# A change to a kernel

A Trainium2 kernel in Tile. Each change is traced through the code before it is run; then its result is given, and at the end why.

## The inputs

From the reference program:

~~~python
D_MODEL = 1024
BATCH = 1
SEQ = 2048
DEPTH = 1
CHUNK = 64
RWKV_HEADS = 16
RWKV_HEAD_DIM = 64
RWKV_WIDTH = RWKV_HEADS * RWKV_HEAD_DIM
DECAY_LORA = 64
ICLR_LORA = 64
S5_GROUPS = 32
S5_GROUP_DIM = 16
S5_WIDTH = S5_GROUPS * S5_GROUP_DIM
S5_STATE = 64
SHIFT_WIDTH = 3 * RWKV_WIDTH + DECAY_LORA + ICLR_LORA
IN_WIDTH = SHIFT_WIDTH + RWKV_WIDTH + 2 * S5_WIDTH + 2 * D_MODEL
SPLIT_POINTS = (SHIFT_WIDTH,
                SHIFT_WIDTH + RWKV_WIDTH,
                SHIFT_WIDTH + RWKV_WIDTH + S5_WIDTH,
                SHIFT_WIDTH + RWKV_WIDTH + 2 * S5_WIDTH,
                SHIFT_WIDTH + RWKV_WIDTH + 2 * S5_WIDTH + D_MODEL)
RWKV_SPLITS = (RWKV_WIDTH, 2 * RWKV_WIDTH, 3 * RWKV_WIDTH, 3 * RWKV_WIDTH + DECAY_LORA)
RMS_EPS = 1e-6
LNX_EPS = 64e-5
DT_MIN = 1e-3
DT_MAX = 1e-1
kernel_name = 'rwkv7_s5_gated_hybrid_block'
_first_inputs = setup_inputs
_narrow_inputs = setup_inputs
~~~

The reference program's inputs, by name, type and shape:

~~~text
x: float32 [1, 2048, 1024]
norm_g: float32 [1, 1024]
w_in: float32 [1, 1024, 7296]
mu_shift: float32 [1, 3200]
w0: float32 [1, 1024]
w_up: float32 [1, 64, 1024]
a0: float32 [1, 1024]
a_up: float32 [1, 64, 1024]
k_k: float32 [1, 1024]
k_a: float32 [1, 1024]
r_k: float32 [1, 16, 64]
lnx_g: float32 [1, 1024]
lnx_b: float32 [1, 1024]
lam_re: float32 [1, 32, 64]
lam_im: float32 [1, 32, 64]
log_dt: float32 [1, 32]
b_re: float32 [1, 32, 64, 16]
b_im: float32 [1, 32, 64, 16]
c_re: float32 [1, 32, 16, 64]
c_im: float32 [1, 32, 16, 64]
d_skip: float32 [1, 32, 16]
w_glu: float32 [1, 512, 1024]
b_glu: float32 [1, 1024]
p_a: float32 [1, 1024, 1024]
p_b: float32 [1, 512, 1024]
w_out: float32 [1, 1024, 1024]
final_g: float32 [1024]
~~~

## The kernel

This version passes the check below. Parts that the changes do not touch are left out, as marked.

~~~python
import math
from itertools import chain
from contextlib import ExitStack
import concourse.bass as bass
import concourse.tile as tile
from concourse import mybir
from concourse._compat import with_exitstack
from concourse.masks import make_identity
F32 = mybir.dt.float32
F32R = mybir.dt.float32r
AF = mybir.ActivationFunctionType
ALU = mybir.AluOpType
PSUM = bass.MemoryType.PSUM
DRAM = bass.MemoryType.DRAM
P = 128
T = 2048
D = 1024
NP = 8
TB = 512
NTB = T // TB
# ... lines 21 to 23 left out
GB = 4
# ... lines 25 to 99 left out
):
    nc = tc.nc
    pe, act, pool, sp = nc.tensor, nc.scalar, nc.gpsimd, nc.sync
# ... lines 103 to 106 left out
    w_in, w_glu, p_a, p_b, w_out = w_in[0], w_glu[0], p_a[0], p_b[0], w_out[0]
    const = ctx.enter_context(tc.tile_pool(name="const", bufs=1))
    wp = ctx.enter_context(tc.tile_pool(name="wp", bufs=2))
    psg = ctx.enter_context(tc.tile_pool(name="psg", bufs=2, space=PSUM))
    psm = ctx.enter_context(tc.tile_pool(name="psm", bufs=3, space=PSUM))
# ... lines 112 to 116 left out
    sb_d = [dtile(f"sb_d{i}", [D, TB]) for i in range(NTB)]
    ga_d = [dtile(f"ga_d{i}", [D, TB]) for i in range(NTB)]
    gb_d = [dtile(f"gb_d{i}", [512, TB]) for i in range(NTB)]
    pa_d = [dtile(f"pa_d{i}", [D, TB]) for i in range(NTB)]
# ... lines 121 to 127 left out
    ones = wp.tile([P, 4, P], F32, tag="raw", name="ones")[:, 0, :]
# ... lines 129 to 154 left out
        sp.dma_start(out=nrows, in_=norm_g[0].rearrange("(n p) -> n p", p=P))
        yield
        o = 0
        for src, n in ((mu_shift, 25), (w0, 8), (a0, 8), (k_k, 8), (k_a, 8), (r_k, 8), (lnx_g, 8), (lnx_b, 8), (d_skip, 4), (b_glu, 8)):
# ... lines 159 to 186 left out
    def dma_w(src, nk, name, alt=False):
        raws = []
        for a in range(0, nk, 4):
            if a and alt:
                raw = hp.tile([P, 4, P], F32, tag="xa", name=f"raw_{name}_{a}")
            else:
                raw = wp.tile([P, 4, P], F32, tag="raw", name=f"raw_{name}_{a}")
# ... lines 194 to 196 left out
    rest_ = []
    def split_later(hi, lo, src):
        act.copy(hi, src)
        rest_.append(lambda: dve.tensor_tensor(out=lo, in0=src, in1=hi.bitcast(F32), op=ALU.subtract))
    def split_w(raw, name, later=False):
        hi = wp.tile([P, 4, P], F32R, tag="whi", bufs=3, name=f"whi_{name}")
        lo = wp.tile([P, 4, P], F32R, tag="wlo", bufs=3, name=f"wlo_{name}")
        (split_later if later else split)(hi, lo, raw)
        return hi, lo
    def load_w(src, nk, name):
        return [split_w(raw, f"{name}_{i}") for i, raw in enumerate(dma_w(src, nk, name))]
    def gemm_g(ps, w, xs, nk, n=2):
        xhi, xlo = xs
        for k in range(nk):
            hi, lo = w[k // 4]
# ... lines 212 to 216 left out
    def gemm(ps, w, xs, nk):
        for _ in gemm_g(ps, w, xs, nk):
            pass
    def split(hi, lo, src, scale=None):
        if scale is None:
            act.copy(hi, src)
            dve.tensor_tensor(out=lo, in0=src, in1=hi.bitcast(F32), op=ALU.subtract)
        else:
            act.activation(out=hi, in_=src, func=AF.Copy, scale=scale)
            dve.scalar_tensor_tensor(out=lo, in0=src, scalar=scale, in1=hi.bitcast(F32), op0=ALU.mult, op1=ALU.subtract)
    phr = ctx.enter_context(ExitStack())
    hp = phr.enter_context(tc.tile_pool(name="hp", bufs=2, side="right"))
    phz = ctx.enter_context(ExitStack())
    zp = phz.enter_context(tc.tile_pool(name="zp", bufs=3, side="right"))
    gp = phz.enter_context(tc.tile_pool(name="gp", bufs=2, side="right"))
    ph1 = ExitStack()
    if True:
        one = ph1.enter_context(tc.tile_pool(name="one", bufs=1))
        phu = ExitStack()
        u1 = phu.enter_context(tc.tile_pool(name="u1", bufs=1, side="right"))
        sm = ph1.enter_context(tc.tile_pool(name="sm", bufs=3))
        pst = phu.enter_context(tc.tile_pool(name="pst", bufs=2, space=PSUM))
        pso = phu.enter_context(tc.tile_pool(name="pso", bufs=1, space=PSUM))
# ... lines 240 to 246 left out
        HS = (slice(0, 64), slice(64, 128))
        def drain(g):
            for _ in g:
                pass
# ... lines 251 to 260 left out
        H, XW, XA, Z, GT, U = {}, {}, {}, {}, {}, {}
# ... lines 262 to 264 left out
        def rstd(ss):
            dve.tensor_tensor(out=ss[:, 0:1], in0=ss[:, 0:1], in1=ss[:, 1:2], op=ALU.add)
            dve.tensor_scalar(out=ss[:, 0:1], in0=ss[:, 0:1], scalar1=1.0 / D, scalar2=1e-6, op0=ALU.mult, op1=ALU.add)
            pool.tensor_tensor(out=ss[:, 0:1], in0=ss[:, 0:1], in1=mhalf, op=ALU.pow)
        def turn(tb, j, q, xq):
# ... lines 270 to 273 left out
            for i in range(4):
                k = 4 * q + i
                hi, lo = hhi[:, k, j * P:(j + 1) * P], hlo[:, k, j * P:(j + 1) * P]
# ... lines 277 to 280 left out
        def phase_a_early(tb, first):
# ... lines 282 to 287 left out
            def front(j):
                ss = sss[j] = sm.tile([P, 2], F32, tag="ss", name=f"ss_{tb}_{j}")
# ... lines 290 to 305 left out
            for j in range(NJ):
                if j == 2:
                    first.split(1)
                    drain(par)
# ... lines 310 to 321 left out
        def load_x(tb, j, q):
            if tb < NTB and j < TB // P:
                t0 = tb * TB + j * P
# ... lines 325 to 330 left out
        SS = {}
        def square(tb, j, q):
# ... lines 333 to 335 left out
                SS[tb, j] = sm.tile([P, 2], F32, tag="ss", name=f"ss_{tb}_{j}")
            ss = SS[tb, j]
# ... lines 338 to 340 left out
        def phase_a_second(tb):
            new_h(tb)
            def front(j):
                if j < TB // P:
                    for q in range(2):
                        ss = square(tb, j, q)
                    rstd(ss)
                    return ss
            ss = front(0)
            yield
            for j in range(TB // P):
# ... lines 352 to 357 left out
                ss = front(j + 1)
                yield
        def phase_a_late(tb):
# ... lines 361 to 368 left out
            for j in range(TB // P):
                nxt = (tb, j + 1) if j + 1 < TB // P else (tb + 1 if tb > 1 else NTB, 0)
                ss = square(tb, j, 1)
# ... lines 372 to 381 left out
        def shift(ps, dst, ci):
            act.activation(out=dst, in_=ps, func=AF.Copy, scale=omm(ci))
            def rest():
                dve.scalar_tensor_tensor(out=dst[:, 1:TB], in0=ps[:, 0:TB - 1], scalar=mu(ci), in1=dst[:, 1:TB], op0=ALU.mult, op1=ALU.add)
                dve.scalar_tensor_tensor(out=dst[:, 0:1], in0=carry[:, ci:ci + 1], scalar=mu(ci), in1=dst[:, 0:1], op0=ALU.mult, op1=ALU.add)
                act.copy(carry[:, ci:ci + 1], ps[:, TB - 1:TB])
# ... lines 388 to 396 left out
        def settle():
            for _ in range(len(rest_)):
                rest_.pop(0)()
        class Job:
# ... lines 401 to 410 left out
            def split(self, i):
                self.dma()
                while len(self.w) <= i:
                    self.w.append(split_w(self.raws[len(self.w)], f"{self.name}_{len(self.w)}", True))
            def run(self):
# ... lines 416 to 418 left out
                for a in range(2):
                    self.split(a)
                    hi, lo = self.w[a]
# ... lines 422 to 442 left out
        def stream(js):
            js = list(js)
# ... lines 445 to 449 left out
            for i, j in enumerate(js):
                nxt = js[i + 1] if i + 1 < len(js) else None
# ... lines 452 to 478 left out
        def with_bg(js, g, gap, end=True):
# ... lines 480 to 489 left out
        def lora(tbs):
            def fin(tb, ps):
                zl = gp.tile([P, TB], F32, tag="sq", name=f"zl{tb}")
# ... lines 493 to 495 left out
                def more():
# ... lines 497 to 520 left out
        def extra(kind, i, tbs):
            c0 = base[kind] + i * P
            def fin(tb, ps):
                nm = f"{kind}{i}_{tb}"
                t = gp.tile([P, TB], F32, tag="sq", name="ex" + nm)
                if kind == "gb" or kind == "ga":
                    act.activation(out=t, in_=ps, func=AF.Tanh, scale=0.5)
                    def rest():
                        GA.add((kind, i, tb))
                        dve.scalar_tensor_tensor(out=t, in0=t, scalar=1.0, in1=ps, op0=ALU.add, op1=ALU.mult)
                        pool.dma_start(out=(gb_d if kind == "gb" else ga_d)[tb][i * P:(i + 1) * P, :], in_=t)
# ... lines 532 to 542 left out
        def load_ya(tb):
# ... lines 544 to 547 left out
            for k in range(9):
                while k < 8 and (k, tb) not in YA:
                    yield
                if k < 8:
                    raws.append(gp.tile([P, TB], F32, tag="xh", name=f"yraw{tb}_{k}"))
# ... lines 553 to 596 left out
        def prep1(p, tb):
# ... lines 598 to 605 left out
            th = u1.tile([P, TB], F32, tag="tha", name="tha" + n)
# ... lines 607 to 614 left out
            sq = gp.tile([P, TB], F32, tag="sq", name="sq" + n)
            kh = u1.tile([P, TB], F32, tag="kh", name="kh" + n)
            act.activation(out=kh, in_=th, func=AF.Identity, bias=col(49, p, pd), scale=col(41, p, pd))
            yield
            act.activation(out=sq, in_=k, func=AF.Square, scale=col(41, p))
            dve.tensor_tensor_scan(out=g, data0=smask.rearrange("p c t -> p (c t)"), data1=g, initial=0.0, op0=ALU.mult, op1=ALU.add)
            yield
            dve.scalar_tensor_tensor(out=th, in0=th, scalar=1.0, in1=k, op0=ALU.add, op1=ALU.mult)
# ... lines 623 to 625 left out
            act.activation(out=en, in_=g, func=AF.Exp, scale=-1.0)
            yield
            pss = psm.tile([P, TB], F32, tag="m", name="pss" + n)
            for c in range(NC // 2):
                pe.matmul(pss[:, 2 * c:2 * c + 2], sq[:, c * P:(c + 1) * P], onec, start=True, stop=True)
            dve.tensor_tensor(out=kh, in0=k, in1=kh, op=ALU.mult)
# ... lines 632 to 640 left out
            dve.tensor_tensor(out=bk[:, :, 1, :], in0=c3(kh), in1=c3(en), op=ALU.mult)
            dve.scalar_tensor_tensor(out=kh, in0=r, scalar=col(57, p), in1=kh, op0=ALU.mult, op1=ALU.mult)
            yield
            dve.scalar_tensor_tensor(out=bk[:, :, 0, :], in0=c3(th), scalar=col(41, p, pd2), in1=c3(en), op0=ALU.mult, op1=ALU.mult)
# ... lines 645 to 649 left out
            dve.scalar_tensor_tensor(out=ar[:, :, 1:C], in0=c3(k)[:, :, 1:C], scalar=col(49, p, pd2), in1=c3(eg)[:, :, 0:C - 1], op0=ALU.mult, op1=ALU.mult)
            dve.tensor_scalar(out=ar[:, :, 0:1], in0=c3(k)[:, :, 0:1], scalar1=col(49, p, pd2), scalar2=None, op0=ALU.mult)
            yield
            pool.tensor_tensor(out=ar[:, :, C:2 * C], in0=c3(r), in1=c3(eg), op=ALU.mult)
# ... lines 654 to 663 left out
        def post1b(p, tb):
            n = f"_{p}_{tb}"
            u = U[p, tb]
            sq = u1.tile([P, TB], F32, tag="ysq", name="ysq" + n)
            act.activation(out=sq, in_=u["y"], func=AF.Square)
            u["ysq"] = sq
            gt = GT[p, tb] = gp.tile([P, TB], F32, tag="gt", bufs=1, name="gt" + n)
            sp.dma_start(out=gt, in_=ga_d[tb][p * P:(p + 1) * P, :])
        def bcast2(dst, src):
            for h in range(2):
                sp.dma_start(out=dst[HS[h]], in_=src[h].partition_broadcast(64))
        def sums(a, b, i):
# ... lines 676 to 686 left out
            if b:
                sp.dma_start(out=sd[0:2, :], in_=rows[0:2, :])
            if a:
                sp.dma_start(out=sd[2:4, :], in_=rows[32:34, :])
            if b:
                cmp_ = sm.tile([P, 8], F32, tag="cmp", name=f"cmp{i}")
                sp.dma_start(out=cmp_, in_=sd[0:2].rearrange("r (a b) -> (r a) b", b=8))
# ... lines 694 to 697 left out
            if b:
                dve.tensor_scalar(out=cmp_, in0=cmp_, scalar1=1.0 / 64, scalar2=64e-5, op0=ALU.mult, op1=ALU.add)
                pool.tensor_tensor(out=cmp_, in0=cmp_, in1=mhalf.to_broadcast([P, 8]), op=ALU.pow)
                sp.dma_start(out=sd2.rearrange("r (a b) -> (r a) b", b=8), in_=cmp_)
# ... lines 702 to 704 left out
            if a:
                rkv_ = U[a]["rkv"] = rkb
                dve.tensor_tensor(out=rkv_, in0=rkb, in1=U[a]["v"], op=ALU.mult)
                DONE["v"] += 1
            yield
        def post2(p, tb):
            n = f"_{p}_{tb}"
            u = U.pop((p, tb))
            y = u["y"]
            dve.scalar_tensor_tensor(out=y, in0=y, scalar=col(65, p), in1=u["rs"], op0=ALU.mult, op1=ALU.mult)
            yield
            dve.scalar_tensor_tensor(out=y, in0=u["rkv"], scalar=col(73, p), in1=y, op0=ALU.add, op1=ALU.add)
            yield
            gt = GT.pop((p, tb))
            dve.scalar_tensor_tensor(out=gt, in0=y, scalar=0.5, in1=gt, op0=ALU.mult, op1=ALU.mult)
            sp.dma_start(out=ya_d[tb][p * P:(p + 1) * P, :], in_=gt)
            YA.add((p, tb))
            yield
        am = amask.rearrange("p a t -> p (a t)").unsqueeze(1)
        def prep2(p, tb):
# ... lines 725 to 729 left out
            for c2 in range(NC // 4):
# ... lines 731 to 735 left out
                cs_ = slice(4 * c2, 4 * c2 + 4)
                for h in (1, 0):
                    for i in range(4):
                        c = 4 * c2 + i
                        act.activation(out=at[HS[h], c, 0, h, :], in_=pas[h][HS[h], i, 0:C], func=AF.Copy, scale=dd[HS[h], c:c + 1])
                    h = 1 - h
                    o_ = HS[1 - h]
                    dve.tensor_tensor(out=at[o_, cs_, 0, h, :], in0=pas[h][o_, :, 0:C], in1=am[o_, :, 0:C].to_broadcast([C, 4, C]), op=ALU.mult)
                    dve.tensor_tensor(out=at[:, cs_, 1, h, :], in0=pas[h][:, :, C:2 * C], in1=am[:, :, C:2 * C].to_broadcast([P, 4, C]), op=ALU.mult)
                if c2 == 1:
                    for h in range(2):
                        for b in range(2):
                            s0 = 64 * h + 32 * b
                            sp.dma_start(out=ld[h, b].rearrange("c s t -> s c t"), in_=at[s0:s0 + 32, :, 0, h, 32 * b:32 * b + 32])
# ... lines 750 to 752 left out
            for q in range(4):
                sp.dma_start(out=ix[32 * q:32 * q + 32], in_=ldf)
            bt = up.tile([P, NC, 2, C], F32, tag="BT", name="BT" + n)
            for c2 in range(NC // 4):
                pb = psm.tile([P, 4, P], F32, tag="m", name=f"pb{n}_{c2}")
                cs_ = slice(4 * c2, 4 * c2 + 4)
                for i in range(4):
                    pe.transpose(pb[:, i, :], bk[:, 4 * c2 + i, 0:2, :].rearrange("p a s -> p (a s)"), ident)
                act.copy(bt[:, cs_, 0, :], pb[:, :, 0:C])
                for h in range(2):
                    act.copy(bt[HS[1 - h], cs_, 1, :], pb[HS[h], :, C:2 * C])
# ... lines 764 to 776 left out
            rf = u1.tile([P, 8, 32], F32, tag="RF", name="RF" + n)
            tm = u1.tile([P, 8, 32], F32, tag="TM", name="TM" + n)
            pool.memset(rf, 0.0)
            for q in range(4):
                pool.memset(rf[32 * q:32 * q + 32].rearrange("p a t -> p (a t)")[:, q:q + 36 * 7 + 1:36], 1.0)
            yield
            def solve():
                for s in range(31):
                    na, nt = s // 4 + 1, 31 - s
                    raw_dve.tensor_tensor(
                        out=tm[:, 0:na, 0:nt], in0=rf[:, 0:na, s:s + 1].to_broadcast([P, na, nt]),
                        in1=ix[:, s:s + 1, s + 1:32].to_broadcast([P, na, nt]), op=ALU.mult)
                    yield
                    raw_dve.tensor_tensor(out=rf[:, 0:na, s + 1:32], in0=rf[:, 0:na, s + 1:32], in1=tm[:, 0:na, 0:nt], op=ALU.add)
# ... lines 791 to 797 left out
            assert next(dve.chain, 1) == 1
            rd = drx.tile([2, 2, NC, 8, 4, 32], F32, tag="rd", name="rd" + n)
            rdf = rd.rearrange("h b c a q t -> (h b c) a q t")
            for q in range(4):
                sp.dma_start(out=rdf[:, :, q, :], in_=rf[32 * q:32 * q + 32])
            r64 = up.tile([P, NC, C], F32, tag="R64", name="R64" + n)
            for h in range(2):
                for b in range(2):
                    s0 = 64 * h + 32 * b
                    sp.dma_start(out=r64[s0:s0 + 32, :, 32 * b:32 * b + 32], in_=rd[h, b].rearrange("c a q t -> (a q) c t"))
# ... lines 808 to 836 left out
        def scan(p, tb):
# ... lines 838 to 840 left out
            po = u["po"] = pso.tile([P, TB], F32, tag="o", name="po" + n)
            for c in range(NC):
# ... lines 843 to 849 left out
                for h in range(2):
                    act.activation(out=us[HS[h]], in_=cur[HS[h], HS[h]], func=AF.Copy, scale=dec[HS[h]])
# ... lines 852 to 858 left out
                dve.tensor_scalar(out=cur[0:64, 0:64], in0=pu[0:64, 0:C], scalar1=dd[0:64, c:c + 1], scalar2=None, op0=ALU.mult)
                act.activation(out=cur[64:128, 64:128], in_=pu[64:128, 0:C], func=AF.Copy, scale=dd[64:128, c:c + 1])
# ... lines 861 to 864 left out
                for h in range(2):
                    if c + 1 < NC:
                        nxt = su[HS[h], c + 1, HS[h]]
                    elif tb % 2 == 0:
                        nxt = U[p, tb + 1]["su"][HS[h], 0, HS[h]]
                    else:
                        nxt = ust[HS[h], p, :]
                    (raw_dve if h == 0 else dve).scalar_tensor_tensor(out=nxt, in0=pn[HS[h], 0:C], scalar=dec[HS[h]], in1=us[HS[h]], op0=ALU.mult, op1=ALU.add)
# ... lines 873 to 875 left out
        MU, AD, SU = ALU.mult, ALU.add, ALU.subtract
        S5 = {}
        def tt(o_, a, b, op):
            dve.tensor_tensor(out=o_, in0=a, in1=b, op=op)
        def ts(o_, a, s1, op0, s2=None, op1=None):
            if op1 is None:
                dve.tensor_scalar(out=o_, in0=a, scalar1=s1, scalar2=None, op0=op0)
            else:
                dve.tensor_scalar(out=o_, in0=a, scalar1=s1, scalar2=s2, op0=op0, op1=op1)
        def s5_setup():
            pages = {}
            def st(name, shape=None, tag=None):
                shape = shape or [P, G]
                n = math.prod(shape[1:])
                key = tag or "r"
                pg = pages.get(key)
                if pg is None or pg[1] + n > TB:
                    pg = pages[key] = [zp.tile([P, TB], F32, tag=key, bufs=4 if key == "v" else 3, name="s5_" + name), 0]
                t_ = pg[0][:, pg[1]:pg[1] + n]
                pg[1] += n
                if len(shape) == 2:
                    return t_
                return t_.rearrange("p (a b) -> p a b", b=shape[2]) if len(shape) == 3 else t_.rearrange("p (a b c) -> p a b c", b=shape[2], c=shape[3])
            lam = u1.tile([G, 2, 2, C], F32, tag="kh", name="lamrows")
            for i, s in enumerate((lam_re, lam_im)):
                for j in range(2):
                    sp.dma_start(out=lam[:, i, j, :], in_=s[0])
            dt = st("dt")
            sp.dma_start(out=dt, in_=log_dt[0].partition_broadcast(P))
# ... lines 905 to 907 left out
            for i, s in enumerate((c_re, c_im)):
                cr = st(f"cl{i}", [P, 4, C], "k")
                sp.dma_start(out=cr, in_=s[0].rearrange("(a g) h p -> (g h) a p", a=4))
                crs.append(cr)
# ... lines 912 to 915 left out
            sp.dma_start(out=dcol.rearrange("(h s) g -> s h g", s=SC)[0], in_=d_skip[0].rearrange("g h -> h g"))
# ... lines 917 to 919 left out
            for i, t_ in enumerate((lr, li)):
                ps = psm.tile([P, 512], F32, tag="m", name=f"lamps{i}")
                pe.transpose(ps[:, 0:G], lam[:, i].rearrange("g a p -> g (a p)"), ident[0:G, 0:G])
                dve.tensor_copy(t_, ps[:, 0:G])
# ... lines 924 to 931 left out
            def exp_(o_, i_):
# ... lines 933 to 935 left out
                if loads:
                    t_, h_, s = loads.pop(0)
                    sp.dma_start(out=t_[64 * h_:64 * h_ + 64], in_=s[0].rearrange("g p h -> p g h"))
# ... lines 939 to 942 left out
                if loads:
                    t_, h_, s = loads.pop(0)
                    sp.dma_start(out=t_[64 * h_:64 * h_ + 64], in_=s[0].rearrange("g p h -> p g h"))
                ts(o_, t2, 1.0 / math.factorial(8), MU)
                for i in range(7, 0, -1):
                    dve.scalar_tensor_tensor(out=o_, in0=o_, scalar=1.0 / math.factorial(i), in1=t2, op0=AD, op1=MU)
                    if i % 2:
                        yield
                ts(o_, o_, 1.0, AD)
# ... lines 952 to 954 left out
                tt(o_, o_, kif, MU)
# ... lines 956 to 969 left out
            act.activation(out=t1, in_=ang, func=AF.Sin, scale=0.5)
# ... lines 971 to 1060 left out
            for i, cr in enumerate(crs):
                for a in range(4):
                    ps = psm.tile([P, 512], F32, tag="m", name=f"cps{i}_{a}")
                    pe.transpose(ps[0:64, 0:P], cr[:, a, :], ident)
                    src = ps[0:64, 0:P].rearrange("p (g h) -> p g h", h=16)
                    gs = slice(8 * a, 8 * a + 8)
                    if i == 0:
                        act.copy(cst1[0:64, gs, :], src)
                        act.activation(out=cst2[64:128, gs, :], in_=src, func=AF.Copy, scale=-1.0)
                    else:
                        act.activation(out=cst1[64:128, gs, :], in_=src, func=AF.Copy, scale=-1.0)
                        act.activation(out=cst2[0:64, gs, :], in_=src, func=AF.Copy, scale=-1.0)
# ... lines 1073 to 1090 left out
        def s5_run(gm):
            ph2 = ExitStack()
            s1 = ph2.enter_context(tc.tile_pool(name="s5c", bufs=1))
            sa = ph2.enter_context(tc.tile_pool(name="s5a", bufs=2))
# ... lines 1095 to 1101 left out
            for t_ in pps_:
                dve.memset(t_[:, 0:1], 0.0)
            def tables_e(B):
                cw = s1.tile([P, 2, GB, NCH + 1], F32, tag="cw", name=f"cw{B}")
                gs = slice(GB * B, GB * B + GB)
# ... lines 1107 to 1110 left out
                while m < NCH:
                    lo, nw = cw[:, :, :, 1:m + 1], cw[:, :, :, m + 1:2 * m + 1]
# ... lines 1113 to 1116 left out
                    if m < 64:
                        tt(tmp[:, :, :, 0:m], lo, ei, MU)
                        yield
                        tt(nw, lo, er, MU)
                        yield
                    else:
                        for g in range(GB):
                            for dst, k in ((tmp[:, :, g, 0:m], 1), (nw[:, :, g], 0)):
                                act.activation(out=dst, in_=lo[:, :, g], func=AF.Copy, scale=p4[:, q, k, GB * B + g:GB * B + g + 1])
# ... lines 1126 to 1136 left out
            def spread(b):
                ce = CE[b] = sb.tile([P, 2, GB, NCH + 1], F32, tag="ce", name=f"ce{b}")
                for j in range(2):
                    sp.dma_start(out=ce[HS[j]], in_=CW[b // 2][HS[b % 2]])
            TM_ = {}
            def tables_m(b):
                gs = slice(GB * b, GB * b + GB)
                n = f"_{b}"
                shp = [P, GB, 16, SC]
                def pw(t_, lo_):
                    return t_[:, lo_:lo_ + SC, gs].rearrange("p s g -> p g s").unsqueeze(2).to_broadcast(shp)
                def cf(t_):
                    return t_[:, gs, :].unsqueeze(3).to_broadcast(shp)
# ... lines 1150 to 1159 left out
                sp.dma_start(out=ur_, in_=us_d[b // 2][r0:r0 + 64].rearrange("(g h) s c -> (h s) g c", h=16))
# ... lines 1161 to 1175 left out
                act.activation(out=m2[:, :, 64:128], in_=ps[:, :, 0:64], func=AF.Copy, scale=-1.0)
                ks = s1.tile([P, GB, 16], F32, tag="ks", name="ks" + n)
                tt(ks, kps, dsel[:, gs, :], AD)
# ... lines 1179 to 1184 left out
                for t in range(SC):
                    pe.matmul(tps[:, t], sel[:, t, :], ks, start=True, stop=True)
                yield
                act.copy(o2[0:64], o1[64:128])
                act.activation(out=o2[64:128], in_=o1[0:64], func=AF.Copy, scale=-1.0)
# ... lines 1190 to 1201 left out
            def middle(j):
                b, g = divmod(j, GB)
                ce = CE[b]
                px = PX.pop(j)
# ... lines 1206 to 1219 left out
            def tail(j):
# ... lines 1221 to 1225 left out
                ya_, yb_ = PX2.pop(j)
# ... lines 1227 to 1229 left out
            def gelu(j):
                b, g = divmod(2 * j, GB)
                yo = hp.tile([P, 2, NCH], F32, tag="xw", name=f"yo{j}")
                act.activation(out=yo, in_=PY.pop(j), func=AF.Gelu_apprx_tanh)
                r0 = 64 * (b % 2) + 16 * g
                if b >= NB - 2:
                    for i in range(2):
                        sp.dma_start(out=YR3[0][r0 + 16 * i:r0 + 16 * i + 16, :], in_=yo[:, i, 0:TB // SC])
                sp.dma_start(out=ys_d[b // 2][r0:r0 + 32].rearrange("(g h) s c -> (h s) g c", h=16), in_=yo)
            def until(g_, done, b):
                while b not in done:
                    next(g_)
            none = iter(())
# ... lines 1243 to 1245 left out
            while 0 not in TM_ or 0 not in CW:
# ... lines 1247 to 1251 left out
                for _ in range(2):
                    if 0 not in CW:
                        next(te)
                if 0 not in TM_:
                    next(tm)
                yield
            yield 1
            sb = phz.enter_context(tc.tile_pool(name="s5b", bufs=2, side="right"))
            psy = ph2.enter_context(tc.tile_pool(name="psy", bufs=2, space=PSUM))
            psk = ph2.enter_context(tc.tile_pool(name="psk", bufs=1, space=PSUM))
            spread(0)
            for i in range(6):
                next(tm, None)
                settle()
                next(gm, None)
            settle()
# ... lines 1268 to 1271 left out
            ys0 = load_ys(0, range(3))
            YR3.append(gp.tile([P, TB], F32, tag="gt", bufs=1, name="ysraw0_3"))
            for j in range(G + 3):
# ... lines 1275 to 1277 left out
                if g == 2 and b % 2 and b + 1 < NB:
                    drain(te)
                    spread(b + 1)
                mid = middle(j) if j < G else none
                for step in range(5):
                    next(mid, None)
# ... lines 1284 to 1289 left out
                    if step == 3:
                        if g == 0 and b + 1 < NB and b:
                            drain(tm)
# ... lines 1293 to 1295 left out
                    next(tm, None)
                    next(te, None)
                    settle()
                    if j >= YJ and step in (0, 4):
                        next(ys0, None)
# ... lines 1301 to 1303 left out
                    while credit >= 1 and LEFT[0] > KEEP:
                        credit -= 1
                        next(gm, None)
            while LEFT[0] > KEEP:
                next(gm)
            drain(ys0)
            ph2.close()
        units = [(p, tb) for half in range(2) for p in range(NP) for tb in (2 * half, 2 * half + 1)]
        NU = len(units)
        exs = [("ga", 0), ("u", 0), ("ga", 1), ("u", 1), ("u", 2), ("u", 3), ("ga", 2), ("gb", 0), ("gb", 1), ("ga", 3), ("gb", 2), ("gb", 3)]
        rest = [("ma", i) for i in range(8)] + [("mb", i) for i in range(8)]
        exs += rest[:1]
        rest = rest[1:]
        for q, m in zip(range(4, 8), (2, 3, 2, 3)):
            exs += [("ga", q)] + rest[:m]
            rest = rest[m:]
        exs += rest
        h0, h1 = (0, 1), (2, 3)
        jobs = []
        it = iter(exs)
        def take(n, tbs):
            return [extra(*next(it), tbs) for _ in range(n)]
# ... lines 1326 to 1332 left out
        it = iter(exs)
        e0 = [next(it) for _ in range(NE0)]
# ... lines 1335 to 1347 left out
        ph3 = ctx.enter_context(ExitStack())
        YS, YR3 = {}, []
        def load_ys(tb, ks):
            if tb not in YS:
                if tb:
                    YS[tb] = [e0.tile([P, 4, TB], F32R, tag="ys" + t_, name=f"ys{t_}{tb}") for t_ in ("hi", "lo")]
                else:
                    YS[tb] = [hp.tile([P, 8, TB], F32R, tag="h" + t_, name=f"ys{t_}{tb}") for t_ in ("hi", "lo")]
            hi, lo = YS[tb]
            for k in ks:
                if k == 3 and tb == 0:
                    raw = YR3[0]
                elif tb:
                    raw = e0.tile([P, TB], F32, tag="ysr", bufs=2, name=f"ysraw{tb}_{k}")
                else:
                    raw = gp.tile([P, TB], F32, tag="xh", name=f"ysraw{tb}_{k}")
                if k < 3 or tb:
                    sp.dma_start(out=raw.rearrange("p (s c) -> p s c", s=SC), in_=ys_d[k][:, :, tb * 64:(tb + 1) * 64])
                yield
                split(hi[:, k, :].rearrange("p (c s) -> p c s", s=SC), lo[:, k, :].rearrange("p (c s) -> p c s", s=SC), raw.rearrange("p (s c) -> p c s", s=SC))
                yield
        def load_4(src, name, i):
            pl, tag = ((e3, "raw"), (wp, "raw"), (hp, "xa"))[i]
            raw = pl.tile([P, 4, P], F32, tag=tag, bufs=2, name=f"raw_{name}")
            pool.dma_start(out=raw, in_=src.rearrange("(k p) c -> p k c", p=P))
            return raw
        WG = {}
        def load_glu(h, m, tb):
            if (h, m, tb) not in WG:
                c0 = 512 * (h - 1) + m * P
                WG[h, m, tb] = load_4(w_glu[:, c0:c0 + P], f"glu{h}{m}_{tb}", h % 2 if tb or m > 1 else 1 + (m + h) % 2)
            return WG[h, m, tb]
        with tc.manual_schedule():
# ... lines 1381 to 1383 left out
            while (0, 0, "v") not in Z:
                next(gm)
# ... lines 1386 to 1388 left out
            for _ in prep1(*units[0]):
                next(gm)
                next(gm)
            credit = 0.0
            none = iter(())
            for n in range(-1, NU + 1):
                credit = OFF if n == 0 else credit if n > NU - 2 else 0.0
                sc = scan(*units[n]) if 0 <= n < NU else none
                p2 = prep2(*units[n + 1]) if n + 1 < NU else none
                a = units[n + 2] if n + 2 < NU else None
                b = units[n - 1] if 1 <= n else None
                a2 = units[n + 1] if n + 1 < NU else None
                p1, sg = none, none
                q2 = post2(*b) if b else none
                if n == NU - 2:
                    setup = s5_setup()
                last = n == NU
                if last:
                    post1(*b)
                    post1b(*b)
                    for _ in setup:
                        settle()
                        next(gm)
                    phup.close()
                    s5, ready = s5_run(gm), None
                for slot in range(13 if last else 24):
                    if slot == 0 and b and not last:
                        post1(*b)
                    next(sc, None)
                    if slot == 1 and b and not last:
                        while ("ga", *b) not in GA:
                            next(gm)
                        post1b(*b)
                    if slot >= 1:
                        next(p2, None)
                    settle()
                    if slot == 3 and (a2 or b):
                        sg = sums(a2, b, f"{n}")
                    if slot in (3, 4, 6 if last else 7, 11):
                        next(sg, None)
                    if a and a[1] % 2 == 0:
                        if slot == 5:
                            lraw = lora_dma(a[0])
                        if slot == 9:
                            lora_w(a[0], a[1] // 2, lraw)
                    if slot == P1 and a:
                        while (*a, "v") not in Z:
                            next(gm)
                        p1 = prep1(*a)
                    next(p1, None)
                    if slot >= (10 if last else P2):
                        next(q2, None)
                    dve.catch_up(2)
                    if (n, slot) >= (NU - 2, 7):
                        for _ in range(2 * (n - NU) + 5):
                            next(setup, None)
                    if last and not ready:
                        ready = next(s5)
                    credit += T32 if last else T31 if n == NU - 1 else T30 if n == NU - 2 else PRO if n < 0 else 1 + DOUBLE.count(slot) - SKIP.count(slot)
                    while credit >= 1:
                        if next(gm, None):
                            break
                        credit -= 1
                drain(sc)
                drain(p2)
                drain(p1)
                drain(q2)
            while not ready:
                ready = next(s5)
            phu.close()
            drain(s5)
            ph1.close()
            e3 = ph3.enter_context(tc.tile_pool(name="e3", bufs=2))
            e0 = ph3.enter_context(tc.tile_pool(name="e0", bufs=1))
            ys0 = load_ys(0, (3,))
            next(ys0)
            for m in range(2):
                for h in (2, 1):
                    load_glu(h, m, 0)
            while next(gm, 0) != 0:
                settle()
            drain(ys0)
            phz.close()
    if True:
# ... lines 1473 to 1546 stand in the diff
_OUTS = [((1, 2048, 1024), 'float32')]
def kernel(**inputs):
    import numpy as _np
    import concourse.bacc as _bacc
    import concourse.tile as _tile
    from concourse import mybir as _mybir
    from concourse.bass_utils import run_bass_kernel_spmd as _run
    nc = _bacc.Bacc("TRN2", target_bir_lowering=False, num_devices=1)
    arrays, args = {}, []
    for name in _INS:
        a = _np.ascontiguousarray(inputs[name])
        arrays[f"in_{name}_dram"] = a
        args.append(nc.dram_tensor(f"in_{name}_dram", a.shape, _mybir.dt.from_np(a.dtype), kind="ExternalInput").ap())
    for i, (shape, dtype) in enumerate(_OUTS):
        dt = _mybir.dt.from_np(_np.dtype(dtype))
        args.append(nc.dram_tensor(f"out_{i}_dram", shape, dt, kind="ExternalOutput").ap())
    with _tile.TileContext(nc) as tc:
        tile_rwkv7_s5_block(tc, *args)
    r = _run(nc, [arrays], core_ids=[0])
    got = tuple(r.results[0][f"out_{i}_dram"] for i in range(len(_OUTS)))
    return got[0]
~~~

## The check

Each version is built for the chip and then run in the instruction-level simulator with its race detector on. The run must end, and the outputs must be finite and agree with the reference within bounds. A version can fail by a data race, a semaphore race, a deadlock, NaN or inf, wrong values, a read of memory that it has not written, or a refusal by the build. The simulator fills memory that was never written with NaN and refuses most reads of bytes that still belong to an earlier tile. Tile gives a tile its slot at its first write; tiles of one tag take their slots in the order in which the code first writes them, while other ready work may be reordered; a deadlock over slots is found when the kernel is built. The race detector takes semaphore waits and drains, with what follows from them, as order. Queue order serves between TensorE's matmuls and transposes, except in the row-tile case below; on another engine it does not order a compute instruction's write after an earlier compute instruction's read, whatever the distance. It also counts as data races, when nothing orders them, two engines on one PSUM bank and 32-partition quadrant, reads included; two matmuls from different row tiles of one tiling mode into one bank and quadrant; and two Pool instructions in which different Q7 cores both read or both write the same 16 partitions, the cores being counted from each operand's start partition. A wait on an engine's compute instruction covers its earlier compute instructions. Most reads of SBUF or PSUM bytes last written under another tensor's name are refused, padding included.

## Change 1, to the kernel above

~~~diff
--- before.py
+++ after.py
@@ -1473,74 +1473,194 @@
         e2 = ph3.enter_context(tc.tile_pool(name="e2", bufs=2))
         e1 = ph3.enter_context(tc.tile_pool(name="e1", bufs=1))
         pso = ph3.enter_context(tc.tile_pool(name="psout", bufs=1, space=PSUM))
-        for tb in range(NTB):
-            if tb:
-                drain(load_ys(tb, range(4)))
-            hi, lo = YS[tb]
-            gb = e1.tile([P, 4, TB], F32, tag="gbl", name=f"gbl{tb}")
-            sp.dma_start(out=gb, in_=gb_d[tb].rearrange("(k p) t -> p k t", p=P))
-            bhi = e1.tile([P, 4, TB], F32R, tag="ybhi", name=f"ybhi{tb}")
-            blo = e1.tile([P, 4, TB], F32R, tag="yblo", name=f"yblo{tb}")
-            for m in range(4):
-                w = [split_w(load_glu(2, m, tb), f"glu2{m}_{tb}")]
-                ps = psg.tile([P, TB], F32, tag="g", name=f"pg2{m}_{tb}")
-                gemm(ps, w, (hi, lo), 4)
-                th = e2.tile([P, TB], F32, tag="gth", name=f"g2th{m}_{tb}")
+        W, RAW, GBL, YB, MH, SGT, XT, OUT, ST = {}, {}, {}, {}, {}, {}, {}, {}, {}
+        WO = []
+        def wsrc(key):
+            kind, tb, m, h = key
+            if kind == "g":
+                return load_glu(h, m, tb)
+            return load_4(p_b[:, m * P:(m + 1) * P], f"pb{m}_{tb}", m % 2)
+        def split_one(key):
+            if key in RAW:
+                kind, tb, m, h = key
+                W[key] = [split_w(RAW.pop(key), f"{kind}{h}{m}_{tb}", True)]
+        def product(key):
+            kind, tb, m, h = key
+            ps = psg.tile([P, TB], F32, tag="g", name=f"p{kind}{h}{m}_{tb}")
+            gemm(ps, W.pop(key), YS[tb] if kind == "g" else YB[tb], 4)
+            return ps
+        def load_gb(tb):
+            GBL[tb] = e1.tile([P, 4, TB], F32, tag="gbl", name=f"gbl{tb}")
+            sp.dma_start(out=GBL[tb], in_=gb_d[tb].rearrange("(k p) t -> p k t", p=P))
+        def load_sg(tb, m):
+            sg = e2.tile([P, TB], F32, tag="sgb", name=f"sgb{m}_{tb}")
+            sp.dma_start(out=sg, in_=sb_d[tb][m * P:(m + 1) * P, :])
+            pa = e2.tile([P, TB], F32, tag="pal", name=f"pal{m}_{tb}")
+            sp.dma_start(out=pa, in_=pa_d[tb][m * P:(m + 1) * P, :])
+            SGT[tb, m] = (sg, pa)
+        def halves(hi, lo, src, scale):
+            act.activation(out=hi, in_=src, func=AF.Copy, scale=scale)
+            rest_.append(lambda: dve.scalar_tensor_tensor(out=lo, in0=src, scalar=scale, in1=hi.bitcast(F32), op0=ALU.mult, op1=ALU.subtract))
+        def close(key, ps):
+            kind, tb, m, h = key
+            if kind == "g" and h == 2:
+                th = ST[m] = e2.tile([P, TB], F32, tag="gth", name=f"g2th{m}_{tb}")
                 act.activation(out=th, in_=ps, func=AF.Tanh, bias=col(57 + 4, m, pd), scale=0.5)
-                dve.scalar_tensor_tensor(out=th, in0=th, scalar=1.0, in1=gb[:, m, :], op0=ALU.add, op1=ALU.mult)
-                w = [split_w(load_glu(1, m, tb), f"glu1{m}_{tb}")]
-                ps = psg.tile([P, TB], F32, tag="g", name=f"pg1{m}_{tb}")
-                gemm(ps, w, (hi, lo), 4)
+                dve.scalar_tensor_tensor(out=th, in0=th, scalar=1.0, in1=GBL[tb][:, m, :], op0=ALU.add, op1=ALU.mult)
+            elif kind == "g":
+                th = ST.pop(m)
                 dve.scalar_tensor_tensor(out=th, in0=ps, scalar=col(85, m), in1=th, op0=ALU.add, op1=ALU.mult)
-                split(bhi[:, m, :], blo[:, m, :], th, scale=0.25)
-            if tb == 0:
-                phr.close()
-                wo = ph3.enter_context(tc.tile_pool(name="wo", bufs=1))
-                fgb = wo.tile([P, D], F32, tag="fgb", name="fgb")
-                sp.dma_start(out=fgb, in_=final_g.partition_broadcast(P))
-                whi = wo.tile([P, 8, D], F32R, tag="wohi", name="wohi")
-                wlo = wo.tile([P, 8, D], F32R, tag="wolo", name="wolo")
-                for k in range(8):
-                    raw = e2.tile([P, 8, P], F32, tag="xres", name=f"woraw{k}")
-                    rf = raw.rearrange("p k c -> p (k c)")
-                    sp.dma_start(out=rf, in_=w_out[k * P:(k + 1) * P, :])
-                    split(whi[:, k, :], wlo[:, k, :], rf)
-            mhi = e1.tile([P, 8, TB], F32R, tag="mhi", name=f"mhi{tb}")
-            mlo = e1.tile([P, 8, TB], F32R, tag="mlo", name=f"mlo{tb}")
-            for m in range(8):
-                w = [split_w(load_4(p_b[:, m * P:(m + 1) * P], f"pb{m}_{tb}", m % 2), f"pb{m}_{tb}")]
-                ps = psg.tile([P, TB], F32, tag="g", name=f"ppb{m}_{tb}")
-                gemm(ps, w, (bhi, blo), 4)
-                sg = e2.tile([P, TB], F32, tag="sgb", name=f"sgb{m}_{tb}")
-                sp.dma_start(out=sg, in_=sb_d[tb][m * P:(m + 1) * P, :])
-                pa = e2.tile([P, TB], F32, tag="pal", name=f"pal{m}_{tb}")
-                sp.dma_start(out=pa, in_=pa_d[tb][m * P:(m + 1) * P, :])
+                halves(YB[tb][0][:, m, :], YB[tb][1][:, m, :], th, 0.25)
+            else:
+                sg, pa = SGT.pop((tb, m))
                 dve.scalar_tensor_tensor(out=sg, in0=sg, scalar=1.0, in1=ps, op0=ALU.add, op1=ALU.mult)
                 dve.tensor_tensor(out=sg, in0=sg, in1=pa, op=ALU.add)
-                split(mhi[:, m, :], mlo[:, m, :], sg, scale=0.5)
-            for j in range(TB // P):
-                t0 = tb * TB + j * P
-                js = slice(j * P, (j + 1) * P)
-                xt = e2.tile([P, D], F32, tag="xres", name=f"xres{tb}_{j}")
-                sp.dma_start(out=xt, in_=x[t0:t0 + P, :])
-                sq = e2.tile([P, D], F32, tag="osq", bufs=1, name=f"osq{tb}_{j}")
-                ss = e2.tile([P, 2], F32, tag="oss", name=f"oss{tb}_{j}")
-                for q in range(2):
-                    ps = pso.tile([P, TB], F32, tag=f"out{q}", name=f"pout{tb}_{j}_{q}")
-                    qs = slice(q * 512, (q + 1) * 512)
-                    for k in range(8):
-                        pe.matmul(ps, mhi[:, k, js], whi[:, k, qs], start=(k == 0), stop=False)
-                        pe.matmul(ps, mhi[:, k, js], wlo[:, k, qs], start=False, stop=False)
-                        pe.matmul(ps, mlo[:, k, js], whi[:, k, qs], start=False, stop=(k == 7))
-                    dve.tensor_tensor(out=xt[:, qs], in0=xt[:, qs], in1=ps, op=ALU.add)
-                    act.activation(out=sq[:, qs], in_=xt[:, qs], func=AF.Square, accum_out=ss[:, q:q + 1])
-                rstd(ss)
+                halves(MH[tb][0][:, m, :], MH[tb][1][:, m, :], sg, 0.5)
+        def load_xt(tb, j):
+            t0 = tb * TB + j * P
+            XT[tb, j] = e2.tile([P, D], F32, tag="xres", name=f"xres{tb}_{j}")
+            sp.dma_start(out=XT[tb, j], in_=x[t0:t0 + P, :])
+        def out_part(tb, j, q, ks, g=False):
+            if (tb, j, q) not in OUT:
+                OUT[tb, j, q] = psg.tile([P, TB], F32, tag="g", name=f"pout{tb}_{j}_{q}") if g else pso.tile([P, TB], F32, tag=f"out{q}", name=f"pout{tb}_{j}_{q}")
+            ps = OUT[tb, j, q]
+            js, qs = slice(j * P, (j + 1) * P), slice(q * 512, (q + 1) * 512)
+            mhi, mlo = MH[tb]
+            whi, wlo = WO
+            for k in ks:
+                pe.matmul(ps, mhi[:, k, js], whi[:, k, qs], start=(k == 0), stop=False)
+                pe.matmul(ps, mhi[:, k, js], wlo[:, k, qs], start=False, stop=False)
+                pe.matmul(ps, mlo[:, k, js], whi[:, k, qs], start=False, stop=(k == 7))
+        def out_close(tb, j, q):
+            ps = OUT.pop((tb, j, q))
+            xt = XT[tb, j]
+            t0 = tb * TB + j * P
+            qs = slice(q * 512, (q + 1) * 512)
+            if q == 0:
+                ST["sq"] = e2.tile([P, D], F32, tag="osq", bufs=1, name=f"osq{tb}_{j}")
+                ST["ss"] = e2.tile([P, 2], F32, tag="oss", name=f"oss{tb}_{j}")
+            sq, ss = ST["sq"], ST["ss"]
+            dve.tensor_tensor(out=xt[:, qs], in0=xt[:, qs], in1=ps, op=ALU.add)
+            act.activation(out=sq[:, qs], in_=xt[:, qs], func=AF.Square, accum_out=ss[:, q:q + 1])
+            if q == 0:
+                return
+            rstd(ss)
+            def rest():
                 for q in range(2):
                     qs = slice(q * 512, (q + 1) * 512)
-                    dve.scalar_tensor_tensor(out=sq[:, qs], in0=xt[:, qs], scalar=ss[:, 0:1], in1=fgb[:, qs], op0=ALU.mult, op1=ALU.mult)
-                    if tb == NTB - 1 and j == TB // P - 1 or q:
-                        o_ = qs if tb == NTB - 1 and j == TB // P - 1 else slice(0, D)
+                    dve.scalar_tensor_tensor(out=sq[:, qs], in0=xt[:, qs], scalar=ss[:, 0:1], in1=ST["fgb"][:, qs], op0=ALU.mult, op1=ALU.mult)
+                    end = tb == NTB - 1 and j == TB // P - 1
+                    if end or q:
+                        o_ = qs if end else slice(0, D)
                         sp.dma_start(out=out[t0:t0 + P, o_], in_=sq[:, o_])
+            rest_.append(rest)
+        def wo_load(k):
+            raw = ST["wo", k] = e2.tile([P, 8, P], F32, tag="xres", name=f"woraw{k}")
+            sp.dma_start(out=raw.rearrange("p k c -> p (k c)"), in_=w_out[k * P:(k + 1) * P, :])
+        def wo_split(k):
+            split_later(WO[0][:, k, :], WO[1][:, k, :], ST.pop(("wo", k)).rearrange("p k c -> p (k c)"))
+        def glu(tb, m):
+            return [("g", tb, m, 2), ("g", tb, m, 1)]
+        plan = [w for m in range(4) for w in glu(0, m)]
+        for tb in range(NTB):
+            more = tb + 1 < NTB
+            for m in range(8):
+                plan.append(("b", tb, m, 0))
+                if m >= 2:
+                    plan.append(("k", tb, m - 2))
+            plan.append(("k", tb, 6))
+            if more:
+                plan += glu(tb + 1, 0)
+                plan.append(("k", tb, 7))
+                plan += [("o", tb, 1, 0, range(8)), ("o", tb, 1, 1, range(8))] + glu(tb + 1, 1)
+                plan += [("o", tb, 2, 0, range(8)), ("o", tb, 2, 1, range(8))] + glu(tb + 1, 2)
+                plan += [("o", tb, 3, 0, range(8))] + glu(tb + 1, 3) + [("o", tb, 3, 1, range(8))]
+            else:
+                plan += [("o", tb, 1, 0, range(6)), ("k", tb, 7), ("o", tb, 1, 0, range(6, 8))]
+                plan += [("o", tb, j, q, range(8)) for j in range(1, 4) for q in range(2) if (j, q) != (1, 0)]
+        keys = [w for w in plan if w[0] in "gb"]
+        ahead = iter(keys)
+        def fetch(n):
+            for _ in range(n):
+                key = next(ahead, None)
+                if key:
+                    RAW[key] = wsrc(key)
+        pend = []
+        ys_ = iter(())
+        with tc.manual_schedule():
+            fetch(4)
+            split_one(keys[0])
+            settle()
+            split_one(keys[1])
+            settle()
+            load_gb(0)
+            for item in plan:
+                kind, tb = item[0], item[1]
+                settle()
+                if kind == "b" and tb == 0 and item[2] == 0:
+                    for f in pend:
+                        f()
+                    pend = []
+                    settle()
+                if kind == "g" and item[2] == 0 and item[3] == 2:
+                    YB[tb] = [e1.tile([P, 4, TB], F32R, tag="yb" + t_, name=f"yb{t_}{tb}") for t_ in ("hi", "lo")]
+                if kind == "b" and item[2] == 0:
+                    if tb == 0:
+                        phr.close()
+                        wo = ph3.enter_context(tc.tile_pool(name="wo", bufs=1))
+                        ST["fgb"] = wo.tile([P, D], F32, tag="fgb", name="fgb")
+                        sp.dma_start(out=ST["fgb"], in_=final_g.partition_broadcast(P))
+                        WO += [wo.tile([P, 8, D], F32R, tag="wo" + t_, name="wo" + t_) for t_ in ("hi", "lo")]
+                        wo_load(0)
+                        wo_load(1)
+                    MH[tb] = [e1.tile([P, 8, TB], F32R, tag="m" + t_, name=f"m{t_}{tb}") for t_ in ("hi", "lo")]
+                    load_sg(tb, 0)
+                nxt = []
+                if kind in "gb":
+                    ps = product(item)
+                    nxt.append(lambda item=item, ps=ps: close(item, ps))
+                    fetch(1)
+                    n = keys.index(item)
+                    if n + 2 < len(keys):
+                        split_one(keys[n + 2])
+                    if kind == "b":
+                        m = item[2]
+                        if m < 7:
+                            load_sg(tb, m + 1)
+                        if tb == 0:
+                            wo_split(m)
+                            if m < 6:
+                                wo_load(m + 2)
+                        if m == 1 and tb + 1 < NTB:
+                            load_gb(tb + 1)
+                            ys_ = load_ys(tb + 1, range(4))
+                        if m >= 2:
+                            next(ys_, None)
+                        if m == 7:
+                            load_xt(tb, 0)
+                elif kind == "k":
+                    for q in range(2):
+                        out_part(tb, 0, q, (item[2],))
+                    if item[2] == 6:
+                        for _ in ys_:
+                            pass
+                    if item[2] == 7:
+                        load_xt(tb, 1)
+                        nxt += [lambda q=q, tb=tb: out_close(tb, 0, q) for q in range(2)]
+                else:
+                    j, q = item[2], item[3]
+                    out_part(tb, j, q, item[4], tb == NTB - 1 and j == 1 and q == 0)
+                    if item[4][-1] == 7:
+                        nxt.append(lambda tb=tb, j=j, q=q: out_close(tb, j, q))
+                        if q == 0 and j + 1 < TB // P:
+                            load_xt(tb, j + 1)
+                for f in pend:
+                    f()
+                pend = nxt
+            settle()
+            for f in pend:
+                f()
+            settle()
 _INS = ['x', 'norm_g', 'w_in', 'mu_shift', 'w0', 'w_up', 'a0', 'a_up', 'k_k', 'k_a', 'r_k', 'lnx_g', 'lnx_b',
         'lam_re', 'lam_im', 'log_dt', 'b_re', 'b_im', 'c_re', 'c_im', 'd_skip', 'w_glu', 'b_glu', 'p_a', 'p_b',
         'w_out', 'final_g']
~~~

### Trace

**1. The diff in order.**
- The serial per-`tb` loop goes. Dicts `W, RAW, GBL, YB, MH, SGT, XT, OUT, ST` and list `WO` arrive.
- Helpers: weight fetch and split (`e3`/`wp`/`hp` raws; `whi`/`wlo`, bufs 3), `product` (psg tag `g`, 2 banks), `load_gb`, `load_sg` (`sgb`, `pal`), `halves` (lo part deferred in `rest_`), `close`, `load_xt` (`xres`), `out_part` (`out0`/`out1`, one buffer each, or `g`), `out_close` (`osq`, `oss`), `wo_load`/`wo_split`.
- A `plan` of items g, b, k, o, run under `tc.manual_schedule()`; each close runs after the next item's matmuls through `pend`.
- Tags, shapes and bufs of e1, e2 and wo match the removed lines (`"yb" + t_` gives `ybhi`/`yblo`, `"m" + t_` gives `mhi`/`mlo`). Space does not grow.

**2. Weight raws.** Keys 0..7 are g0 m0h2, m0h1, m1h2, m1h1, m2h2, m2h1, m3h2, m3h1. `1 + (m + h) % 2` puts key 0 in wp, 1 in hp, 2 in hp, 3 in wp; keys 4 and 6 go to e3, 5 and 7 to wp. Item n runs `fetch(1)`, key n+4, then `split_one(keys[n + 2])`.
- Item 1 fetches key 5 into wp over key 0, split before the loop and settled.
- Item 3 fetches key 7 over key 3, split in item 1, its subtract settled at item 2.
- From key 8 on, e3 and wp alternate (b by `m % 2`, g by `h % 2`), two slots each, so key n+4 replaces key n, split at item n-2.

Is a key ever split before it is fetched? `fetch(4)` covers keys 0 to 3, and item n has fetched through n+4 before it splits n+2. The fetch order holds throughout.

**3. `whi`/`wlo`.** At item n the splits of n, n+1 and n+2 are live; three buffers fit, n+2 replacing n-1, whose product is emitted already. Is lo written before its product? It is queued at item n and emitted by `settle()` opening the next item; product n+2 comes later. Those writes exist in time.

**4. YB.** g(0, m, 1) writes `YB[0][.., m]` in `close`, run at the end of the following item. The last, m=3, would land after b0's product; the special `if kind == "b" and tb == 0 and item[2] == 0` flushes `pend` and settles first. For tb ≥ 1, `("o", tb, 3, 1, ...)` stands between g(tb+1, 3, 1) and b0, so the close runs at the end of o and its lo at b0's `settle()`. All four blocks are written before b0. The old YB had its last reader in b7, before glu(tb+1, 0) begins.

**5. MH.** Order: b0 b1 b2 k0 b3 k1 ... b7 k5 k6. Close of b0 runs at the end of b1 and lo at b2's settle; k0 follows. Middle: close(b4) ends k2, lo settles at b5, k4 comes after b6. Last: close(b7) ends k5, lo at k6's settle; k7 is later still. The last tb's `range(6)` part reads blocks 0 to 5 only. The new MH is first written at the end of the next tb's b1, after all o items.

**6. WO.** `wo_split(m)` runs in b m for tb 0, lo at the next settle; k m comes two b items later, and k7 after k6's settle. `fgb` is loaded before any rest reads it.

**7. PSUM `g`.** Item n's product needs the bank of n-2, closed at the end of n-1. In the last tb, `pout3_1_0` takes a `g` bank after b7 was closed, and no product follows. The k accumulations keep `out0` and `out1` for themselves, so the `start=(k == 0)` clear, bank-wide as the Trainium skill's PSUM page says, hits no other open group.

**8. `out0` at the o(1,0) item, tb < 3.** k7 puts `out_close(tb, 0, 0)` in `nxt`. The next item, o(1,0), writes a new `out0` tile with matmuls before `pend` emits the VectorE read of the old one. Is this a deadlock? The first matmul waits for the old tile's release, hence for `dve.tensor_tensor(out=xt[:, qs], in0=xt[:, qs], in1=ps, ...)`. VectorE's work before that add: the lo subtracts, and the g closes whose products are earlier on TensorE. The add itself needs k7's matmuls, also earlier, and xt 0, loaded at b7. Nothing there needs the new matmul, so no cycle between engines exists: TensorE stalls and VectorE moves on. Only a builder that refused any later-coded work while a first write waits would stop here; other ready work may be placed meanwhile.

**9. The same shape on `xres`.** `wo_load(m + 2)` is issued in b m, while woraw m's last reader is the deferred subtract at the next settle. SP waits for VectorE, which waits for ScalarE's copy and, through close(m-1), for `sg` m-1, loaded earlier. `load_sg(tb, m + 1)` likewise waits for the rest of m-1; that needs product m-1 and the loaded pair, nothing behind it on SP. `load_xt(tb, 2)` in o(1,0) waits for rest of j=0, which needs rstd on Pool and the free `osq`, whose earlier store precedes on SP. The Pool queue's fetches wait only on settled splits. No ring closes.

**10. `osq`, one buffer.** `out_close(tb, 1, 0)` first writes the new sq at the end of o(1,1); `rest` of j=0 was settled at that item's start, so its read and store are emitted. In `rest`, `sq`, `ss`, `xt` and `t0` are locals of that call, not `ST` entries, so later replacement does no harm. For the last j of the last tb the two halves are stored separately, elsewhere the whole row at q=1.

**11. YS and gbl.** `load_ys(tb + 1, range(4))` steps six times in b2..b7 and is exhausted at k6, before glu(tb+1, 0). `yshi` has one buffer; the previous readers, g(tb), are finished in code order. `load_gb(tb + 1)` at b1 follows all closes that read the old gbl. YS[0] and the xa raws lie in hp; `phr.close()` comes after item 7's product and the flush.

**12. Remaining arithmetic.** th carries scale 0.25 and sg 0.5, as in the removed splits. Each lambda put in `nxt` binds what it uses of `item`, `ps`, `q`, `tb`, `j` as defaults. After the plan, settle, the final closes, settle: the last rest is emitted. Leftover `rest_` entries from the earlier phase cannot be seen in full, as `gm` is partly left out; the printed loop settles after each step.

**13. Weighing.** No wrong index, unwritten read or missing flush appeared. The riskiest new access is the new `out0` write ahead of its predecessor's read in step 8; the add in `out_close`, independent of that write, closes it. The leading residual risk is a deadlock at build from these early first writes, then a race. The forecast is a pass.

Verdict before the run: it passes the check (chance of passing: 77 in 100).

### Result

The version passed the check. It also gave the right result on a Trainium2 chip.

## Why change 1 passed

A near version read memory that it had not written, or went out of bounds:

~~~text
RuntimeError: Attempt to read data for sbuf tensor ybhi0_26619 (id: 2954) accessed memory that's potentially conflicting with
  - o1_6_26236 (line 1181, id: 2887)
  - ce7_26294 (line 1138, id: 2898)
~~~

From that version to this one:

~~~diff
--- before.py
+++ after.py
@@ -1597,4 +1597,10 @@
             for item in plan:
                 kind, tb = item[0], item[1]
+                settle()
+                if kind == "b" and tb == 0 and item[2] == 0:
+                    for f in pend:
+                        f()
+                    pend = []
+                    settle()
                 if kind == "g" and item[2] == 0 and item[3] == 2:
                     YB[tb] = [e1.tile([P, 4, TB], F32R, tag="yb" + t_, name=f"yb{t_}{tb}") for t_ in ("hi", "lo")]
@@ -1649,5 +1655,4 @@
                         if q == 0 and j + 1 < TB // P:
                             load_xt(tb, j + 1)
-                settle()
                 for f in pend:
                     f()
~~~

The weakest spot is the last GLU block before the first `p_b` product. A close runs one item late: `close` for g(0, m=3, h=1) would otherwise sit in `pend` until the end of the next item, and that item is b0, whose `gemm` reads all four blocks of `YB[0]`.

The lines under `if kind == "b" and tb == 0 and item[2] == 0:` run `pend`, empty it and call `settle()`. So block 3's hi (ScalarE) and its deferred lo (VectorE) are coded before `product(item)`. The code decides this: a tile read must be coded after its write.

The near version lacks those lines, so b0's matmuls are coded before block 3's close. Its message reports a read of `ybhi0` whose bytes still belong to `o1_6` and `ce7`, two earlier S5 tiles. The message names no block, but block 3 is the likely one: blocks 0 to 2 are closed by the end of item 7.

For tb of 1 or more, the o item of the block before, `("o", tb - 1, 3, 1, range(8))`, stands between g(tb, 3, h=1) and b0. The close then runs at the end of that o item, and the `settle()` at the head of b0 emits its lo in time. The near version lacks that `settle()` as well: its own stands after the item's product, so there this lo too would be coded after b0's matmuls.

The removed loop ran each split directly after its close, so it had no such gap.

The trace in hindsight. Step 4 decided it: it found the late close of m=3, the flush that covers b0 at tb 0, and the o item that covers later tb. Its indices for later tb are one off: with tb as the block of b0, the item is `("o", tb - 1, 3, 1, range(8))` and follows g(tb, 3, 1). The near message confirms the danger.

Step 6 is false in "k m comes two b items later": that holds for m=0 to 5, but k6 comes after b7, one b item after b6. The conclusion stands, since the lo of block 6 is emitted at the `settle()` right after b6.

The pass, which required a build, settles the early-first-write doubts of steps 8 and 9; step 8's remark on a builder that refuses later-coded work was a guess. Step 12 rested on left-out lines for leftover `rest_` entries. The chip run also gave the right result.

To carry over. When a change delays each item's closing writes past the next item's matmuls, check every stage boundary where the very next item reads the last block, and find the flush or the intervening item that puts both the hi and the deferred lo write first.
